# A change to a kernel

A Trainium2 kernel in Tile for eight cores. Each change is traced through the code before it is run; then its result is given, and at the end why.

## The inputs

From the reference program:

~~~python
D_MODEL = 1024
BATCH = 1
SEQ = 512
DEPTH = 2
CTX_LEN = 256
GRID_W = 64
N_MIXERS = 2
N_A_LAYERS = (DEPTH + N_MIXERS - 1) // N_MIXERS
N_B_LAYERS = DEPTH // N_MIXERS
DN_HEADS = 8
DN_HEAD_DIM = D_MODEL // DN_HEADS
DN_INNER = DN_HEADS * DN_HEAD_DIM
DN_CONV = 5
DN_CHUNK = 64
DN_PROJ = 4 * DN_INNER + 4 * DN_HEADS
DA_HEADS = 8
DA_HEAD_DIM = D_MODEL // (2 * DA_HEADS)
DA_INNER = 2 * DA_HEADS * DA_HEAD_DIM
DA_QBLOCK = 128
ROPE_BASE = 10000.0
PEER_HEADS = 8
PEER_NKEYS = 128
PEER_NEXPERTS = PEER_NKEYS * PEER_NKEYS
PEER_DKEY = 256
PEER_TOPK = 16
PEER_TOKBLOCK = 128
PEER_V_SCALE = 0.5
ADA_SCALE = 0.5
EPS = 1e-6
kernel_name = 'hybrid_deltanet_diffattn_peer_dit'
~~~

The reference program's inputs, by name, type and shape, before any split over the cores:

~~~text
x: bfloat16 [1, 512, 1024]
c: bfloat16 [1, 1024]
ctx: bfloat16 [1, 256, 1024]
c_ctx: bfloat16 [1024]
ada_w: bfloat16 [2, 1024, 6144]
ada_b: bfloat16 [2, 6144]
norm1_g: bfloat16 [2, 1024]
norm2_g: bfloat16 [2, 1024]
dn_w_in: bfloat16 [1, 1024, 4128]
dn_conv: bfloat16 [1, 5, 3072]
dn_a_log: bfloat16 [1, 2, 8]
dn_dt_bias: bfloat16 [1, 2, 8]
dn_norm_g: bfloat16 [1, 128]
dn_w_out: bfloat16 [1, 1024, 1024]
da_w_qkv: bfloat16 [1, 1024, 3072]
da_q_norm_g: bfloat16 [1, 64]
da_k_norm_g: bfloat16 [1, 64]
da_lambda: bfloat16 [1, 4, 64]
da_subln_g: bfloat16 [1, 128]
da_w_out: bfloat16 [1, 1024, 1024]
peer_wq: bfloat16 [2, 1024, 2048]
peer_keys: bfloat16 [2, 8, 2, 128, 128]
peer_u: bfloat16 [2, 16384, 1024]
peer_v: bfloat16 [2, 16384, 1024]
~~~

## The kernel

This version passes the check below. Parts that the changes do not touch are left out, as marked.

~~~python
import math
import numpy as np
import concourse.bass as bass
import concourse.tile as tile
from concourse import mybir
F32 = mybir.dt.float32
F32R = mybir.dt.float32r
BF = mybir.dt.bfloat16
F16 = mybir.dt.float16
I32 = mybir.dt.int32
U16 = mybir.dt.uint16
ACT = mybir.ActivationFunctionType
OP = mybir.AluOpType
AX = mybir.AxisListType
PSUM = bass.MemoryType.PSUM
GRP = [list(range(8))]
EPS = 1e-6
LINIT = 0.8 - 0.6 * math.exp(-0.3)
M8 = ("core_a", "core_b", "hbm")
def input_shard_spec():
    return {
        "ada_w": (None, None, M8),
        "ada_b": (None, M8),
        "dn_w_out": (None, None, None),
        "peer_wq": (None, None, M8),
        "peer_keys": (None, M8, None, None, None),
        "peer_u": (None, M8, None),
        "peer_v": (None, M8, None),
    }
def _consts():
    i = np.arange(128)
    r, c = i[:, None], i[None, :]
    b16 = (r // 16) == (c // 16)
    b32 = (r // 32) == (c // 32)
    b64 = (r // 64) == (c // 64)
    f = [
        r == c,
        r <= c,
        r >= c,
        -1.0 * (r > c),
        -1.0 * (r < c),
        b16,
        b32 & ~b16,
        b64 & ~b32,
        ~b64,
        np.broadcast_to(c, (128, 128)),
    ]
    f = np.stack([np.asarray(a, np.float32) for a in f], 1)
    quarter = 16
    inv = (10000.0 ** (-np.arange(quarter, dtype=np.float32) / quarter)).astype(np.float32)
    t = np.arange(512)
    rr = (t // 64).astype(np.float32)
    cc = (t % 64).astype(np.float32)
    ang = np.concatenate([rr[:, None] * inv, cc[:, None] * inv], -1)
    rope = np.stack([np.cos(ang), np.sin(ang)], 1).astype(np.float32)
    rope = rope.reshape(4, 128, 64).transpose(1, 0, 2).copy()
    return f, rope
def kernel(tc, ins, outs):
    nc = tc.nc
    V, S, P, T, Y = nc.vector, nc.scalar, nc.gpsimd, nc.tensor, nc.sync
    cnp, rnp = _consts()
    cst_d = nc.inline_tensor(cnp.reshape(128, 1280), name="cstf")
    rope_d = nc.inline_tensor(rnp.reshape(128, 256), name="ropef")
    iot_d = nc.inline_tensor(np.broadcast_to(np.tile(np.arange(128, dtype=np.int32), 2)[None], (128, 256)).copy(), name="ioti")
    pid = nc.partition_id()
    main = tc.tile_pool(name="main", bufs=1)
    mp = main.__enter__()
    def tl(shape, dt, name, pool=mp, **kw):
        return pool.tile(shape, dt, name=name, **kw)
    cst = tl([128, 10, 128], F32, "cst")
    Y.dma_start(out=cst[:], in_=cst_d[:, :].rearrange("p (a b) -> p a b", a=10))
    identf = cst[:, 0, :]
    identb = tl([128, 128], BF, "identb")
    identh = tl([128, 128], F16, "identh")
    iotah = tl([128, 128], F16, "iotah")
    V.tensor_copy(out=identb[:], in_=identf)
    V.tensor_copy(out=identh[:], in_=identf)
    V.tensor_copy(out=iotah[:], in_=cst[:, 9, :])
    iot = tl([128, 2, 128], I32, "iot")
    Y.dma_start(out=iot[:], in_=iot_d[:, :].rearrange("p (a b) -> p a b", a=2))
    epsc = tl([128, 1], F32, "epsc")
# ... lines 82 to 84 left out
    UT, VV = {}, {}
    h = tl([96, 1024], F32, "h")
    modc = tl([128, 8, 2, 6, 2], F32, "modc")
    modT = tl([128, 2, 2, 48], F32, "modT")
    gcol = tl([128, 32], F32, "gcol")
    cvw = tl([128, 15], F32, "cvw")
    def allgather(dst, src, pat):
        with tc.collective(replica_groups=GRP, shared_outs=[dst], sems=1) as cc:
            cc.remote_dma_broadcast_einops(dst, src, remote_sem=cc.sems[0], repeat=pat)
            cc.wait_inc(cc.sems[0], 16, acquire=[dst])
    def alltoall(dst, src, pat):
        with tc.collective(replica_groups=GRP, shared_outs=[dst], sems=1) as cc:
            cc.remote_dma_broadcast_einops(dst, src, remote_sem=cc.sems[0], rearrange=pat)
            cc.wait_inc(cc.sems[0], 16, acquire=[dst])
    def rstd_of(out, ssq, n, eps_ap):
        S.activation(out=out, in_=ssq, func=ACT.Sqrt, bias=eps_ap, scale=1.0 / n)
        V.reciprocal(out=out, in_=out)
    with tc.tile_pool(name="ada", bufs=1) as ap_, tc.tile_pool(name="adaps", bufs=1, space=PSUM) as pp:
        rows = tl([128, 128], BF, "rows", ap_)
        V.memset(rows[:], 0.0)
        Y.dma_start(out=rows[0:8, :], in_=ins["c"][:, :].rearrange("o (k p) -> (o k) p", p=128))
        Y.dma_start(out=rows[8:16, :], in_=ins["c_ctx"][:].rearrange("(k p) -> k p", p=128))
        Y.dma_start(out=rows[16:28, :], in_=ins["ada_b"][:, :].rearrange("l (j p) -> (l j) p", p=128))
        Y.dma_start(out=rows[28:44, :], in_=ins["norm1_g"][:, :].rearrange("l (j p) -> (l j) p", p=128))
        Y.dma_start(out=rows[44:60, :], in_=ins["norm2_g"][:, :].rearrange("l (j p) -> (l j) p", p=128))
        for s in range(3):
            Y.dma_start(out=rows[60 + 5 * s:65 + 5 * s, :], in_=ins["dn_conv"][0, :, bass.ds(pid * 128 + 1024 * s, 128)])
        aw = tl([128, 2, 8, 768], BF, "aw", ap_)
        for l in range(2):
# ... lines 114 to 117 left out
        V.tensor_copy(out=cb[:], in_=rps[:])
        V.tensor_copy(out=gcol[:], in_=cb[:, 28:60])
        V.tensor_copy(out=cvw[:], in_=cb[:, 60:75])
        sc = tl([128, 2, 8], F32, "sc", ap_)
        S.activation(out=sc[:], in_=cb[:, 0:16].rearrange("p (c k) -> p c k", c=2), func=ACT.Silu)
        sh = tl([128, 8, 2, 2], F16, "sh", ap_)
        V.tensor_copy(out=sh[:, :, 0, :], in_=sc[:].rearrange("p c k -> p k c"))
        V.tensor_tensor(out=sh[:, :, 1, :], in0=sc[:].rearrange("p c k -> p k c"), in1=sh[:, :, 0, :], op=OP.subtract)
# ... lines 126 to 134 left out
        V.tensor_copy(out=mtmp[:], in_=mps[:])
        V.tensor_tensor(out=mmv, in0=mtmp[:, :, 0:2], in1=mtmp[:, :, 2:4], op=OP.add)
        V.tensor_tensor(out=mmv, in0=mmv, in1=cb[:, 16:28].unsqueeze(2).to_broadcast([128, 12, 2]), op=OP.add)
        allgather(modc[:].rearrange("p r l j c -> p r (l j c)"), mm[:].rearrange("p l j c -> p (l j c)"), "R p f -> S p R f")
        for l in range(2):
            for c in range(2):
                V.tensor_copy(out=modT[:, l, c, :].rearrange("p (r j) -> p r j", r=8), in_=modc[:, :, l, :, c])
    def mvec(l, c, v, k):
        return modT[:, l, c, 8 * v + k: 8 * v + k + 1]
    gs = tl([128, 2, 2, 2, 8], F32, "gs")
    for l in range(2):
# ... lines 146 to 150 left out
    def gate_rows(l, v, pool, psp, name):
        g = tl([96, 1024], F32, name, pool)
        src = tl([128, 8, 96], F32, name + "s", pool, tag="gsrc")
        V.tensor_copy(out=src[:, :, 0:64], in_=modT[:, l, 0, 8 * v:8 * v + 8].unsqueeze(2).to_broadcast([128, 8, 64]))
        V.tensor_copy(out=src[:, :, 64:96], in_=modT[:, l, 1, 8 * v:8 * v + 8].unsqueeze(2).to_broadcast([128, 8, 32]))
        for hf in range(2):
            ps = tl([96, 512], F32, "grps", psp, bufs=1)
            for k in range(4):
                T.transpose(ps[:, k * 128:(k + 1) * 128], src[:, hf * 4 + k, :], identf)
            S.copy(out=g[:, hf * 512:(hf + 1) * 512], in_=ps[:])
        return g
    ogr = tl([128, 8, 96], F32R, "ogr")
    with tc.tile_pool(name="mx", bufs=1) as xp:
        zt = tl([128, 6, 132], F32, "zt", xp)
        cvT = tl([128, 3, 768], F32, "cvT", xp)
        mxw = tc.tile_pool(name="mxw", bufs=1)
# ... lines 167 to 169 left out
        aT = tl([128, 8, 768], F32R, "aT", xw)
        with tc.tile_pool(name="mxa", bufs=1) as xa, tc.tile_pool(name="mxap", bufs=4, space=PSUM) as pa:
# ... lines 172 to 182 left out
            xs = tl([128, 6, 1024], BF, "xs", xa)
            Y.dma_start(out=xs[:, 0:2, :], in_=ins["ctx"][0].rearrange("(n p) d -> p n d", p=128))
            Y.dma_start(out=xs[:, 2:6, :], in_=ins["x"][0].rearrange("(n p) d -> p n d", p=128))
            ssq = tl([128, 6], F32, "ssq", xa)
            junk = tl([128, 1024], F32, "junk", xa)
            for n in range(6):
                S.activation(out=junk[:], in_=xs[:, n, :], func=ACT.Square, accum_out=ssq[:, n:n + 1])
            rs = tl([128, 6], F32, "rs", xa)
            rstd_of(rs[:], ssq[:], 1024.0, epsc[:])
            xn = tl([128, 6, 1024], F32, "xn", xa)
            for n in range(6):
                V.tensor_scalar(out=xn[:, n, :], in0=xs[:, n, :], scalar1=rs[:, n:n + 1], scalar2=None, op0=OP.mult)
            for k in range(8):
                ps = tl([128, 512], F32, "tpx", pa)
                for n in range(4):
                    T.transpose(ps[:, n * 128:(n + 1) * 128], xn[:, 2 + n, k * 128:(k + 1) * 128], identf)
                V.tensor_scalar(out=aT[:, k, 256:768], in0=ps[:], scalar1=gs[:, 0, 0, 0, k:k + 1], scalar2=mvec(0, 0, 0, k), op0=OP.mult, op1=OP.add)
                ps2 = tl([128, 256], F32, "tpx2", pa)
                for n in range(2):
                    T.transpose(ps2[:, n * 128:(n + 1) * 128], xn[:, n, k * 128:(k + 1) * 128], identf)
                S.activation(out=aT[:, k, 0:256], in_=ps2[:], func=ACT.Identity, scale=gs[:, 0, 0, 1, k:k + 1], bias=mvec(0, 1, 0, k))
        pcv = tl([128, 3, 776], F32R, "pcv", xw)
        with tc.tile_pool(name="mxb", bufs=1) as xb, tc.tile_pool(name="mxbp", bufs=2, space=PSUM) as pb:
# ... lines 206 to 235 left out
        sz = tl([128, 6, 128], F32, "sz", xp)
        S.activation(out=sz[:], in_=zt[:, :, 0:128], func=ACT.Silu)
        qkv = tl([128, 6, 3, 128], F32, "qkv", xp)
        with tc.tile_pool(name="mxc", bufs=1) as xc, tc.tile_pool(name="mxcp", bufs=3, space=PSUM) as pc_:
# ... lines 240 to 274 left out
            G = tl([128, 12], F32, "G", xp)
            GT = tl([128, 12], F32, "GT", xp)
# ... lines 277 to 296 left out
        kT = tl([128, 6, 128], F32R, "kT", xp)
        qT = tl([128, 6, 128], F32R, "qT", xp)
        X = tl([128, 12, 128], F32R, "X", xp)
        vb = tl([128, 12, 128], F32R, "vb", xp)
        kbg = tl([128, 12, 128], F32R, "kbg", xp)
        kd = tl([128, 12, 128], F32R, "kd", xp)
        qdT = tl([128, 12, 128], F32R, "qdT", xp)
        nwT = tl([128, 12, 128], F32R, "nwT", xp)
        qkT = tl([128, 12, 128], F32R, "qkT", xp)
        with tc.tile_pool(name="mxd", bufs=1) as xd, tc.tile_pool(name="mxdp", bufs=6, space=PSUM) as pd:
            def bank():
                return pd.tile([128, 4, 128], F32, name="bk", tag="bk")
# ... lines 309 to 345 left out
            A = tl([128, 12, 128], F32, "A", xd)
# ... lines 347 to 355 left out
            N = tl([128, 12, 128], F32, "N", xd)
            for u0 in (0, 4, 8):
                ps = bank()
                for i in range(4):
                    T.transpose(ps[:, i, :], A[:, u0 + i, :], identf)
                S.copy(out=N[:, u0:u0 + 4, :], in_=ps[:])
            def masked(src, m, name):
                o = tl([128, 12, 128], F16, name, xd)
                V.tensor_tensor(out=o[:], in0=src[:], in1=cst[:, m, :].unsqueeze(1).to_broadcast([128, 12, 128]), op=OP.mult)
                return o
            Pk = masked(N, 5, "Pk")
            PT = masked(A, 5, "PT")
            Xh = tl([128, 12, 128], F16, "Xh", xd)
            XT = tl([128, 12, 128], F16, "XT", xd)
            V.tensor_tensor(out=Xh[:], in0=Pk[:], in1=cst[:, 0, :].unsqueeze(1).to_broadcast([128, 12, 128]), op=OP.add)
            V.tensor_tensor(out=XT[:], in0=PT[:], in1=cst[:, 0, :].unsqueeze(1).to_broadcast([128, 12, 128]), op=OP.add)
            def mm4(u0, lhs, rhs, acc=None):
                ps = bank()
                for i in range(4):
                    if acc is not None:
                        T.matmul(ps[:, i, :], identh[:], acc[:, u0 + i, :], start=True, stop=False)
                    T.matmul(ps[:, i, :], lhs[:, u0 + i, :], rhs[:, u0 + i, :], start=(acc is None), stop=True)
                return ps
# ... lines 379 to 394 left out
            for lv, m in enumerate((6, 7, 8)):
                LT = masked(A, m, f"LT{lv}")
# ... lines 397 to 414 left out
        oo = tl([128, 2, 6, 128], F32, "oo", xp)
        with tc.tile_pool(name="mxe", bufs=2) as xe, tc.tile_pool(name="mxep", bufs=2, space=PSUM) as pe:
            st = [None, None]
            order = [[0, 1, 2, 3, 4, 5], [1, 0, 5, 4, 3, 2]]
            for step in range(6):
                for d in range(2):
# ... lines 421 to 438 left out
                    op_ = tl([128, 128], F32, f"op{d}", pe)
# ... lines 440 to 443 left out
        ot = tl([128, 6, 128], F32, "ot", xp)
        V.tensor_tensor(out=ot[:], in0=oo[:, 0], in1=oo[:, 1], op=OP.add)
        with tc.tile_pool(name="mxf", bufs=1) as xf, tc.tile_pool(name="mxfp", bufs=2, space=PSUM) as pf:
# ... lines 447 to 468 left out
    def residual_and_norm(l, tn, mps_list, pool, psp, F, lo):
        g1 = gate_rows(l, 2, pool, psp, "g1")
        for hf in range(2):
            sl = slice(hf * 512, hf * 512 + 512)
            V.tensor_tensor(out=g1[0:tn, sl], in0=g1[0:tn, sl], in1=mps_list[hf][0:tn, :], op=OP.mult)
            V.tensor_tensor(out=h[0:tn, sl], in0=h[0:tn, sl], in1=g1[0:tn, sl], op=OP.add)
    def norm_transpose(l, w, tn, pool, psp, emit):
        junk = tl([96, 1024], F32, "njunk", pool)
        ss = tl([96, 1], F32, "nss", pool)
        S.activation(out=junk[0:tn, :], in_=h[0:tn, :], func=ACT.Square, accum_out=ss[0:tn, :])
        rr = tl([96, 1], F32, "nrr", pool)
        rstd_of(rr[0:tn, :], ss[0:tn, :], 1024.0, epsc[0:tn, :])
        V.tensor_scalar(out=junk[0:tn, :], in0=h[0:tn, :], scalar1=rr[0:tn, :], scalar2=None, op0=OP.mult)
        fT = tl([128, 8, tn], F32, "fT", pool)
        vs = 0 if w == 0 else 3
        for k in range(8):
            ps = tl([128, 96], F32, "ntp", psp)
            T.transpose(ps[:, 0:tn], junk[0:tn, k * 128:(k + 1) * 128], identf[0:tn, 0:tn])
            V.tensor_scalar(out=fT[:, k, 0:64], in0=ps[:, 0:64], scalar1=gs[:, l, w, 0, k:k + 1], scalar2=mvec(l, 0, vs, k), op0=OP.mult, op1=OP.add)
            if tn > 64:
                V.tensor_scalar(out=fT[:, k, 64:96], in0=ps[:, 64:96], scalar1=gs[:, l, w, 1, k:k + 1], scalar2=mvec(l, 1, vs, k), op0=OP.mult, op1=OP.add)
        return fT
    def load_peer_tables(l, pool, psp):
        for c in range(16):
            ut = tl([128, 1024], BF, "utmp", pool)
            Y.dma_start(out=ut[:], in_=ins["peer_u"][l, c * 128:(c + 1) * 128, :])
            ps = tl([128, 8, 128], BF, "utp", psp)
            for k in range(8):
                T.transpose(ps[:, k, :], ut[:, k * 128:(k + 1) * 128], identb[:])
            (V.tensor_copy if c % 2 else S.copy)(out=UT[l][:, c], in_=ps[:])
            Y.dma_start(out=VV[l][:, c, :], in_=ins["peer_v"][l, c * 128:(c + 1) * 128, :])
    def peer(l, tn):
        nj = tn // 16
        tabs = tc.tile_pool(name=f"tab{l}", bufs=1)
        tp = tabs.__enter__()
        UT[l] = tl([128, 16, 8, 128], BF, f"UT{l}", tp)
        VV[l] = tl([128, 16, 1024], BF, f"VV{l}", tp)
        with tc.tile_pool(name=f"ld{l}", bufs=3) as lp, tc.tile_pool(name=f"ldp{l}", bufs=2, space=PSUM) as lpp:
            load_peer_tables(l, lp, lpp)
        with tc.tile_pool(name=f"pr{l}", bufs=1) as pr:
            F = tl([128, 8, 8, tn], F16, "F", pr)
            act = tl([128, 16, nj, 8, 16], F16, "act", pr)
            Gr = tl([128, 8, 16, tn], F16, "Gr", pr)
            xk = tl([128, 3, tn], F16, "xk", pr)
            with tc.tile_pool(name=f"pa{l}", bufs=1) as pa, tc.tile_pool(name=f"pap{l}", bufs=2, space=PSUM) as pap:
                Flo = tl([128, 8, 8, tn], F16, "Flo", pa)
                fT = norm_transpose(l, 1, tn, pa, pap, None)
                fh = tl([128, 8, tn], F16, "fh", pa)
# ... lines 517 to 525 left out
                kTp = tl([128, 2, 128], BF, "kTp", pap, bufs=1)
# ... lines 527 to 530 left out
                qf = tl([128, 2, nj, 8, 16], F32, "qf", pa)
                for p in range(2):
                    for hf in range(2):
                        ps = tl([128, 4, tn], F32, "qps", pap)
# ... lines 535 to 540 left out
                for j in range(nj):
                    ps = tl([128, 2, 128], F32, "sps", pap)
# ... lines 543 to 551 left out
                ixi = tl([128, nj, 2, 16], I32, "ixi", pa)
# ... lines 553 to 586 left out
                Z = tl([128, nj], F32, "Z", pa)
# ... lines 588 to 608 left out
                snd = tl([16, 8, 3, nj, 16], F16, "snd", pa)
                for f in range(3):
                    ps = tl([16, nj, 128], F16, "xps", pap, bufs=1)
# ... lines 612 to 616 left out
            with tc.tile_pool(name=f"pb{l}", bufs=1) as pb, tc.tile_pool(name=f"pbp{l}", bufs=2, space=PSUM) as pbp:
                Gs = tl([128, 8, 16, tn], F16, "Gs", pb)
                for t0 in range(0, tn, 4):
                    ps = tl([128, 4, 128], F32, "gps", pbp)
                    for i in range(4):
                        t = t0 + i
                        At = tl([128, 128], F16, "At", pb, bufs=4)
                        Bt = tl([128, 128], F16, "Bt", pb, bufs=4)
# ... lines 625 to 627 left out
                    S.copy(out=Gs[:, :, :, t0:t0 + 4].rearrange("p s c t -> p t (s c)"), in_=ps[:])
                alltoall(Gr[:].rearrange("p r c t -> p r (c t)"), Gs[:].rearrange("p s c t -> p s (c t)"), "R p S f -> S p R f")
            with tc.tile_pool(name=f"pc{l}", bufs=1) as pc, tc.tile_pool(name=f"pcp{l}", bufs=3, space=PSUM) as pcp:
                for c in range(16):
                    for hf in range(2):
                        ps = tl([128, 4, tn], F32, "hps", pcp)
                        for k in range(8):
                            T.matmul(ps[:], UT[l][:, c, k, :], F[:, hf * 4:hf * 4 + 4, k, :], start=(k == 0), stop=(k == 7))
                        S.activation(out=act[:, c, :, hf * 4:hf * 4 + 4, :].rearrange("p j r a -> p r j a"), in_=ps[:].rearrange("p r (j a) -> p r j a", a=16), func=ACT.Gelu)
                for c in range(16):
                    V.tensor_tensor(out=act[:, c].rearrange("p j r a -> p r j a"), in0=act[:, c].rearrange("p j r a -> p r j a"),
                                    in1=Gr[:, :, c, :].rearrange("p r (j a) -> p r j a", a=16), op=OP.mult)
                ys = tl([128, nj, 1024], F16, "ys", pc)
                yo = tl([tn, 8, 1024], F16, "yo", pc)
                for j in range(nj):
                    for hf in range(2):
                        ps = tl([128, 512], F32, "yps", pcp)
                        for c in range(16):
                            T.matmul(ps[:], act[:, c, j].rearrange("p r a -> p (r a)"), VV[l][:, c, hf * 512:(hf + 1) * 512], start=(c == 0), stop=(c == 15))
                        (V.tensor_copy if hf else S.copy)(out=ys[:, j, hf * 512:(hf + 1) * 512], in_=ps[:])
                alltoall(yo[:], ys[:], "R (S a) j d -> S (j a) R d")
                g2 = gate_rows(l, 5, pc, pcp, "g2")
                for hf in range(2):
                    sl = slice(hf * 512, hf * 512 + 512)
                    ps = tl([tn, 512], F32, "hps", pcp)
                    for r in range(8):
                        T.matmul(ps[:], identh[0:tn, 0:tn], yo[:, r, sl], start=(r == 0), stop=(r == 7))
                    V.tensor_tensor(out=g2[0:tn, sl], in0=g2[0:tn, sl], in1=ps[:], op=OP.mult)
                    V.tensor_tensor(out=h[0:tn, sl], in0=h[0:tn, sl], in1=g2[0:tn, sl], op=OP.add)
        tabs.__exit__(None, None, None)
    with tc.tile_pool(name="t0", bufs=1) as t0, tc.tile_pool(name="t0p", bufs=2, space=PSUM) as t0p:
        hx = tl([96, 1024], BF, "hx", t0)
        Y.dma_start(out=hx[0:64, :], in_=ins["x"][0, bass.ds(pid * 64, 64), :])
        Y.dma_start(out=hx[64:96, :], in_=ins["ctx"][0, bass.ds(pid * 32, 32), :])
        V.tensor_copy(out=h[:], in_=hx[:])
        wob = tl([128, 8, 1024], BF, "wob", t0)
        Y.dma_start(out=wob[:], in_=ins["dn_w_out"][0].rearrange("(k p) f -> p k f", p=128))
# ... lines 665 to 667 left out
        for hf in range(2):
# ... lines 669 to 673 left out
    peer(0, 96)
    with tc.tile_pool(name="dx", bufs=1) as dx:
# ... lines 676 to 678 left out
        with tc.tile_pool(name="da", bufs=1) as da, tc.tile_pool(name="dap", bufs=2, space=PSUM) as dap:
# ... lines 680 to 742 left out
        with tc.tile_pool(name="db", bufs=2) as db, tc.tile_pool(name="dbp", bufs=2, space=PSUM) as dbp:
            kT1 = tl([128, 6, 128], F16, "kT1", dx)
            qT1 = tl([128, 4, 128], F16, "qT1", dx)
            for n in range(6):
                ps = tl([128, 2, 128], F16, "tqk", dbp)
# ... lines 748 to 768 left out
            for n in range(4):
# ... lines 770 to 803 left out
                pt = tl([128, 2, 128], F16, "tqk", dbp)
# ... lines 805 to 807 left out
        with tc.tile_pool(name="t1", bufs=1) as t1, tc.tile_pool(name="t1p", bufs=2, space=PSUM) as t1p:
# ... lines 809 to 817 left out
    peer(1, 64)
    with tc.tile_pool(name="of", bufs=1) as of:
        hb = tl([64, 1024], BF, "hb", of)
        V.tensor_copy(out=hb[:], in_=h[0:64, :])
        ho = tl([64, 8, 1024], BF, "ho", of)
        allgather(ho[:], hb[:], "R p f -> S p R f")
        Y.dma_start(out=outs[0][0].rearrange("(r p) d -> p r d", p=64), in_=ho[:])
    main.__exit__(None, None, None)
~~~

## The check

Each version is built for the chip and then run in the instruction-level simulator with its race detector on. The run must end, and the outputs must be finite and agree with the reference within bounds. A version can fail by a data race, a semaphore race, a deadlock, NaN or inf, wrong values, a read of memory that it has not written, or a refusal by the build. The simulator fills memory that was never written with NaN and refuses most reads of bytes that still belong to an earlier tile. Tile gives a tile its slot at its first write; tiles of one tag take their slots in the order in which the code first writes them, while other ready work may be reordered; a deadlock over slots is found when the kernel is built. The race detector takes semaphore waits and drains, with what follows from them, as order. Queue order serves between TensorE's matmuls and transposes, except in the row-tile case below; on another engine it does not order a compute instruction's write after an earlier compute instruction's read, whatever the distance. It also counts as data races, when nothing orders them, two engines on one PSUM bank and 32-partition quadrant, reads included; two matmuls from different row tiles of one tiling mode into one bank and quadrant; and two Pool instructions in which different Q7 cores both read or both write the same 16 partitions, the cores being counted from each operand's start partition. A wait on an engine's compute instruction covers its earlier compute instructions. Most reads of SBUF or PSUM bytes last written under another tensor's name are refused, padding included.

## Change 1, to the kernel above

~~~diff
--- before.py
+++ after.py
@@ -55,9 +55,12 @@
     rope = np.stack([np.cos(ang), np.sin(ang)], 1).astype(np.float32)
     rope = rope.reshape(4, 128, 64).transpose(1, 0, 2).copy()
     return f, rope
-def kernel(tc, ins, outs):
+def kernel(tc, ins, outs, dbg=None):
     nc = tc.nc
     V, S, P, T, Y = nc.vector, nc.scalar, nc.gpsimd, nc.tensor, nc.sync
+    def D(name, ap):
+        if dbg is not None:
+            dbg(nc, name, ap)
     cnp, rnp = _consts()
     cst_d = nc.inline_tensor(cnp.reshape(128, 1280), name="cstf")
     rope_d = nc.inline_tensor(rnp.reshape(128, 256), name="ropef")
@@ -83,6 +86,8 @@
     epsd = tl([128, 1], F32, "epsd")
     V.memset(epsd[:], EPS * 128.0)
     UT, VV = {}, {}
+    ldps = tc.tile_pool(name="ldps", bufs=1, space=PSUM)
+    lpp = ldps.__enter__()
     h = tl([96, 1024], F32, "h")
     modc = tl([128, 8, 2, 6, 2], F32, "modc")
     modT = tl([128, 2, 2, 48], F32, "modT")
@@ -109,7 +114,7 @@
         Y.dma_start(out=rows[44:60, :], in_=ins["norm2_g"][:, :].rearrange("l (j p) -> (l j) p", p=128))
         for s in range(3):
             Y.dma_start(out=rows[60 + 5 * s:65 + 5 * s, :], in_=ins["dn_conv"][0, :, bass.ds(pid * 128 + 1024 * s, 128)])
-        aw = tl([128, 2, 8, 768], BF, "aw", ap_)
+        aw = tl([128, 2, 8, 768], BF, "aw", mp, tag="VV")
         for l in range(2):
             Y.dma_start(out=aw[:, l], in_=ins["ada_w"][l].rearrange("(k p) f -> p k f", p=128))
         rps = tl([128, 128], BF, "rps", pp)
@@ -139,6 +144,7 @@
         for l in range(2):
             for c in range(2):
                 V.tensor_copy(out=modT[:, l, c, :].rearrange("p (r j) -> p r j", r=8), in_=modc[:, :, l, :, c])
+    D("modT", modT[:].rearrange("p l c t -> p (l c t)"))
     def mvec(l, c, v, k):
         return modT[:, l, c, 8 * v + k: 8 * v + k + 1]
     gs = tl([128, 2, 2, 2, 8], F32, "gs")
@@ -154,7 +160,7 @@
         V.tensor_copy(out=src[:, :, 0:64], in_=modT[:, l, 0, 8 * v:8 * v + 8].unsqueeze(2).to_broadcast([128, 8, 64]))
         V.tensor_copy(out=src[:, :, 64:96], in_=modT[:, l, 1, 8 * v:8 * v + 8].unsqueeze(2).to_broadcast([128, 8, 32]))
         for hf in range(2):
-            ps = tl([96, 512], F32, "grps", psp, bufs=1)
+            ps = tl([96, 512], F32, "grps", psp, tag="sm")
             for k in range(4):
                 T.transpose(ps[:, k * 128:(k + 1) * 128], src[:, hf * 4 + k, :], identf)
             S.copy(out=g[:, hf * 512:(hf + 1) * 512], in_=ps[:])
@@ -162,7 +168,11 @@
     ogr = tl([128, 8, 96], F32R, "ogr")
     with tc.tile_pool(name="mx", bufs=1) as xp:
         zt = tl([128, 6, 132], F32, "zt", xp)
-        cvT = tl([128, 3, 768], F32, "cvT", xp)
+        sz = tl([128, 6, 128], F32, "sz", xp)
+        qkv = tl([128, 6, 3, 128], F32, "qkv", xp)
+        mxv = tc.tile_pool(name="mxv", bufs=1)
+        xv = mxv.__enter__()
+        cvT = tl([128, 3, 768], F32, "cvT", xv)
         mxw = tc.tile_pool(name="mxw", bufs=1)
         xw = mxw.__enter__()
         wz = tl([128, 8, 132], F32R, "wz", xw)
@@ -180,27 +190,26 @@
             pv = nc.vector.partition_id()
             V.tensor_copy(out=wz[:, :, 128:132],
                           in_=wab[:].rearrange("p k (a h) -> p k a h", a=4)[:, :, :, bass.ds(pv, 1)].squeeze(3))
-            xs = tl([128, 6, 1024], BF, "xs", xa)
-            Y.dma_start(out=xs[:, 0:2, :], in_=ins["ctx"][0].rearrange("(n p) d -> p n d", p=128))
-            Y.dma_start(out=xs[:, 2:6, :], in_=ins["x"][0].rearrange("(n p) d -> p n d", p=128))
             ssq = tl([128, 6], F32, "ssq", xa)
-            junk = tl([128, 1024], F32, "junk", xa)
+            rs = tl([128, 6], F32, "rs", xa)
+            xnT = tl([128, 8, 768], F32, "xnT", mp, tag="UT")
             for n in range(6):
-                S.activation(out=junk[:], in_=xs[:, n, :], func=ACT.Square, accum_out=ssq[:, n:n + 1])
-            rs = tl([128, 6], F32, "rs", xa)
-            rstd_of(rs[:], ssq[:], 1024.0, epsc[:])
-            xn = tl([128, 6, 1024], F32, "xn", xa)
-            for n in range(6):
-                V.tensor_scalar(out=xn[:, n, :], in0=xs[:, n, :], scalar1=rs[:, n:n + 1], scalar2=None, op0=OP.mult)
+                xs = tl([128, 1024], BF, "xs", xa, bufs=3)
+                src = ins["ctx"][0, n * 128:(n + 1) * 128, :] if n < 2 else ins["x"][0, (n - 2) * 128:(n - 1) * 128, :]
+                Y.dma_start(out=xs[:], in_=src)
+                xn = tl([128, 1024], F32, "xn", xa, bufs=2)
+                S.activation(out=xn[:], in_=xs[:], func=ACT.Square, accum_out=ssq[:, n:n + 1])
+                rstd_of(rs[:, n:n + 1], ssq[:, n:n + 1], 1024.0, epsc[:])
+                V.tensor_scalar(out=xn[:], in0=xs[:], scalar1=rs[:, n:n + 1], scalar2=None, op0=OP.mult)
+                for hf in range(2):
+                    ps = tl([128, 4, 128], F32, "tpx", pa)
+                    for k in range(4):
+                        T.transpose(ps[:, k, :], xn[:, (hf * 4 + k) * 128:(hf * 4 + k + 1) * 128], identf)
+                    (V.tensor_copy if hf else S.copy)(out=xnT[:, hf * 4:hf * 4 + 4, n * 128:(n + 1) * 128], in_=ps[:])
             for k in range(8):
-                ps = tl([128, 512], F32, "tpx", pa)
-                for n in range(4):
-                    T.transpose(ps[:, n * 128:(n + 1) * 128], xn[:, 2 + n, k * 128:(k + 1) * 128], identf)
-                V.tensor_scalar(out=aT[:, k, 256:768], in0=ps[:], scalar1=gs[:, 0, 0, 0, k:k + 1], scalar2=mvec(0, 0, 0, k), op0=OP.mult, op1=OP.add)
-                ps2 = tl([128, 256], F32, "tpx2", pa)
-                for n in range(2):
-                    T.transpose(ps2[:, n * 128:(n + 1) * 128], xn[:, n, k * 128:(k + 1) * 128], identf)
-                S.activation(out=aT[:, k, 0:256], in_=ps2[:], func=ACT.Identity, scale=gs[:, 0, 0, 1, k:k + 1], bias=mvec(0, 1, 0, k))
+                V.tensor_scalar(out=aT[:, k, 256:768], in0=xnT[:, k, 256:768], scalar1=gs[:, 0, 0, 0, k:k + 1], scalar2=mvec(0, 0, 0, k), op0=OP.mult, op1=OP.add)
+                S.activation(out=aT[:, k, 0:256], in_=xnT[:, k, 0:256], func=ACT.Identity, scale=gs[:, 0, 0, 1, k:k + 1], bias=mvec(0, 1, 0, k))
+        D("aT", aT[:].bitcast(F32).rearrange("p k t -> p (k t)"))
         pcv = tl([128, 3, 776], F32R, "pcv", xw)
         with tc.tile_pool(name="mxb", bufs=1) as xb, tc.tile_pool(name="mxbp", bufs=2, space=PSUM) as pb:
             dg = tl([128, 15, 128], F32R, "dg", xb)
@@ -233,9 +242,9 @@
                 S.activation(out=cvT[:, s, 256:768], in_=pl[:], func=ACT.Silu)
                 S.activation(out=cvT[:, s, 0:256], in_=pc[:], func=ACT.Silu)
         mxw.__exit__(None, None, None)
-        sz = tl([128, 6, 128], F32, "sz", xp)
+        D("cvT", cvT[:].rearrange("p s t -> p (s t)"))
+        D("zt", zt[:].rearrange("p s t -> p (s t)"))
         S.activation(out=sz[:], in_=zt[:, :, 0:128], func=ACT.Silu)
-        qkv = tl([128, 6, 3, 128], F32, "qkv", xp)
         with tc.tile_pool(name="mxc", bufs=1) as xc, tc.tile_pool(name="mxcp", bufs=3, space=PSUM) as pc_:
             for n in range(6):
                 ps = tl([128, 3, 128], F32, "tq", pc_)
@@ -294,15 +303,19 @@
             S.activation(out=ld[:], in_=GT[:], func=ACT.Exp)
             beG = tl([128, 12], F32, "beG", xp)
             V.tensor_tensor(out=beG[:], in0=beta[:].rearrange("p d n -> p (d n)"), in1=eG[:], op=OP.mult)
-        kT = tl([128, 6, 128], F32R, "kT", xp)
-        qT = tl([128, 6, 128], F32R, "qT", xp)
-        X = tl([128, 12, 128], F32R, "X", xp)
-        vb = tl([128, 12, 128], F32R, "vb", xp)
-        kbg = tl([128, 12, 128], F32R, "kbg", xp)
-        kd = tl([128, 12, 128], F32R, "kd", xp)
-        qdT = tl([128, 12, 128], F32R, "qdT", xp)
-        nwT = tl([128, 12, 128], F32R, "nwT", xp)
-        qkT = tl([128, 12, 128], F32R, "qkT", xp)
+        D("G", G[:])
+        mxv.__exit__(None, None, None)
+        mxq = tc.tile_pool(name="mxq", bufs=1)
+        xq = mxq.__enter__()
+        kT = tl([128, 6, 128], F32R, "kT", xq)
+        qT = tl([128, 6, 128], F32R, "qT", xq)
+        X = tl([128, 12, 128], F32R, "X", xq)
+        vb = tl([128, 12, 128], F32R, "vb", xq)
+        kbg = tl([128, 12, 128], F32R, "kbg", xq)
+        kd = tl([128, 12, 128], F32R, "kd", xq)
+        qdT = tl([128, 12, 128], F32R, "qdT", xq)
+        nwT = tl([128, 12, 128], F32R, "nwT", xq)
+        qkT = tl([128, 12, 128], F32R, "qkT", xq)
         with tc.tile_pool(name="mxd", bufs=1) as xd, tc.tile_pool(name="mxdp", bufs=6, space=PSUM) as pd:
             def bank():
                 return pd.tile([128, 4, 128], F32, name="bk", tag="bk")
@@ -343,7 +356,7 @@
                 for n in range(3):
                     T.matmul(ps[:, n, :], kT[:, n0 + n, :], qT[:, n0 + n, :], start=True, stop=True)
                 V.tensor_copy(out=kq[:, n0:n0 + 3, :], in_=ps[:, 0:3, :])
-            A = tl([128, 12, 128], F32, "A", xd)
+            A = tl([128, 12, 128], F16, "A", xd)
             for d in range(2):
                 sl = slice(6 * d, 6 * d + 6)
                 tmp = tl([128, 6, 128], F32, "Etmp", xd)
@@ -353,20 +366,19 @@
                 for n in range(6):
                     u = 6 * d + n
                     V.scalar_tensor_tensor(out=A[:, u, :], in0=kk[:, n, :], scalar=beta[:, d, n:n + 1], in1=Es[:, u, :], op0=OP.mult, op1=OP.mult)
-            N = tl([128, 12, 128], F32, "N", xd)
+            Pk = tl([128, 12, 128], F16, "Pk", xd, tag="P2", bufs=2)
             for u0 in (0, 4, 8):
-                ps = bank()
+                ps = pd.tile([128, 4, 128], F16, name="bkh", tag="bk")
                 for i in range(4):
-                    T.transpose(ps[:, i, :], A[:, u0 + i, :], identf)
-                S.copy(out=N[:, u0:u0 + 4, :], in_=ps[:])
-            def masked(src, m, name):
-                o = tl([128, 12, 128], F16, name, xd)
+                    T.transpose(ps[:, i, :], A[:, u0 + i, :], identh[:])
+                V.tensor_tensor(out=Pk[:, u0:u0 + 4, :], in0=ps[:], in1=cst[:, 5, :].unsqueeze(1).to_broadcast([128, 4, 128]), op=OP.mult)
+            def masked(src, m, name, tag, bufs):
+                o = tl([128, 12, 128], F16, name, xd, tag=tag, bufs=bufs)
                 V.tensor_tensor(out=o[:], in0=src[:], in1=cst[:, m, :].unsqueeze(1).to_broadcast([128, 12, 128]), op=OP.mult)
                 return o
-            Pk = masked(N, 5, "Pk")
-            PT = masked(A, 5, "PT")
-            Xh = tl([128, 12, 128], F16, "Xh", xd)
-            XT = tl([128, 12, 128], F16, "XT", xd)
+            PT = masked(A, 5, "PT", "P2T", 2)
+            Xh = tl([128, 12, 128], F16, "Xh", xd, tag="Xn", bufs=2)
+            XT = tl([128, 12, 128], F16, "XT", xd, tag="XTn", bufs=2)
             V.tensor_tensor(out=Xh[:], in0=Pk[:], in1=cst[:, 0, :].unsqueeze(1).to_broadcast([128, 12, 128]), op=OP.add)
             V.tensor_tensor(out=XT[:], in0=PT[:], in1=cst[:, 0, :].unsqueeze(1).to_broadcast([128, 12, 128]), op=OP.add)
             def mm4(u0, lhs, rhs, acc=None):
@@ -393,7 +405,7 @@
                     S.copy(out=XTn[:, sl, :], in_=ps[:])
                 Pk, PT, Xh, XT = P2, P2T, Xn, XTn
             for lv, m in enumerate((6, 7, 8)):
-                LT = masked(A, m, f"LT{lv}")
+                LT = masked(A, m, f"LT{lv}", "LT", 1)
                 W1 = tl([128, 12, 128], F16, f"W1_{lv}", xd, tag="W1")
                 Xn = X if lv == 2 else tl([128, 12, 128], F16, f"Xm_{lv}", xd, tag="Xn", bufs=2)
                 XTn = None if lv == 2 else tl([128, 12, 128], F16, f"XTm_{lv}", xd, tag="XTn", bufs=2)
@@ -412,7 +424,10 @@
                 for i in range(4):
                     T.matmul(ps[:, i, :], kbg[:, u0 + i, :], X[:, u0 + i, :], start=True, stop=True)
                 S.activation(out=nwT[:, u0:u0 + 4, :], in_=ps[:], func=ACT.Copy, scale=-1.0)
-        oo = tl([128, 2, 6, 128], F32, "oo", xp)
+        D("X", X[:].bitcast(F32).rearrange("p u t -> p (u t)"))
+        mxo = tc.tile_pool(name="mxo", bufs=1)
+        xo = mxo.__enter__()
+        oo = tl([128, 2, 6, 128], F32, "oo", xo)
         with tc.tile_pool(name="mxe", bufs=2) as xe, tc.tile_pool(name="mxep", bufs=2, space=PSUM) as pe:
             st = [None, None]
             order = [[0, 1, 2, 3, 4, 5], [1, 0, 5, 4, 3, 2]]
@@ -436,13 +451,14 @@
                         else:
                             V.scalar_tensor_tensor(out=sn[:], in0=s[:].bitcast(F32), scalar=ld[:, u:u + 1], in1=sp[:], op0=OP.mult, op1=OP.add)
                         st[d] = sn
-                    op_ = tl([128, 128], F32, f"op{d}", pe)
+                    op_ = tl([128, 128], F32, f"op{d}", pe, bufs=1)
                     if s is not None:
                         T.matmul(op_[:], qdT[:, u, :], s[:], start=True, stop=False)
                     T.matmul(op_[:], qkT[:, u, :], dl[:], start=(s is None), stop=True)
                     S.copy(out=oo[:, d, n, :], in_=op_[:])
-        ot = tl([128, 6, 128], F32, "ot", xp)
+        ot = tl([128, 6, 128], F32, "ot", xo)
         V.tensor_tensor(out=ot[:], in0=oo[:, 0], in1=oo[:, 1], op=OP.add)
+        D("ot", ot[:].rearrange("p u t -> p (u t)"))
         with tc.tile_pool(name="mxf", bufs=1) as xf, tc.tile_pool(name="mxfp", bufs=2, space=PSUM) as pf:
             ng = tl([128, 128], BF, "ng", xf)
             Y.dma_start(out=ng[:], in_=ins["dn_norm_g"][0].partition_broadcast(128))
@@ -466,6 +482,8 @@
                 T.transpose(ps[:, n, :], og[:, 2 + n, :], identf)
             V.tensor_copy(out=ogT[:, :, 0:64], in_=ps[:].rearrange("p n (s t) -> p (n s) t", t=64))
             alltoall(ogr[:], ogT[:], "R p S f -> S p R f")
+        mxo.__exit__(None, None, None)
+        mxq.__exit__(None, None, None)
     def residual_and_norm(l, tn, mps_list, pool, psp, F, lo):
         g1 = gate_rows(l, 2, pool, psp, "g1")
         for hf in range(2):
@@ -473,46 +491,47 @@
             V.tensor_tensor(out=g1[0:tn, sl], in0=g1[0:tn, sl], in1=mps_list[hf][0:tn, :], op=OP.mult)
             V.tensor_tensor(out=h[0:tn, sl], in0=h[0:tn, sl], in1=g1[0:tn, sl], op=OP.add)
     def norm_transpose(l, w, tn, pool, psp, emit):
-        junk = tl([96, 1024], F32, "njunk", pool)
+        junk = tl([96, 1024], F32, "njunk", pool, tag="g2")
         ss = tl([96, 1], F32, "nss", pool)
         S.activation(out=junk[0:tn, :], in_=h[0:tn, :], func=ACT.Square, accum_out=ss[0:tn, :])
         rr = tl([96, 1], F32, "nrr", pool)
         rstd_of(rr[0:tn, :], ss[0:tn, :], 1024.0, epsc[0:tn, :])
         V.tensor_scalar(out=junk[0:tn, :], in0=h[0:tn, :], scalar1=rr[0:tn, :], scalar2=None, op0=OP.mult)
-        fT = tl([128, 8, tn], F32, "fT", pool)
+        fT = tl([128, 8, tn], F32, "fT", pool, tag="gsrc")
         vs = 0 if w == 0 else 3
         for k in range(8):
-            ps = tl([128, 96], F32, "ntp", psp)
+            ps = tl([128, 96], F32, "ntp", psp, tag="sm")
             T.transpose(ps[:, 0:tn], junk[0:tn, k * 128:(k + 1) * 128], identf[0:tn, 0:tn])
             V.tensor_scalar(out=fT[:, k, 0:64], in0=ps[:, 0:64], scalar1=gs[:, l, w, 0, k:k + 1], scalar2=mvec(l, 0, vs, k), op0=OP.mult, op1=OP.add)
             if tn > 64:
                 V.tensor_scalar(out=fT[:, k, 64:96], in0=ps[:, 64:96], scalar1=gs[:, l, w, 1, k:k + 1], scalar2=mvec(l, 1, vs, k), op0=OP.mult, op1=OP.add)
         return fT
-    def load_peer_tables(l, pool, psp):
+    def load_peer_tables(l):
+        UT[l] = tl([128, 16, 8, 128], BF, f"UT{l}", mp, tag="UT")
+        VV[l] = tl([128, 16, 1024], BF, f"VV{l}", mp, tag="VV")
         for c in range(16):
-            ut = tl([128, 1024], BF, "utmp", pool)
+            ut = tl([128, 1024], BF, "utmp", mp, bufs=2)
             Y.dma_start(out=ut[:], in_=ins["peer_u"][l, c * 128:(c + 1) * 128, :])
-            ps = tl([128, 8, 128], BF, "utp", psp)
+            ps = tl([128, 8, 128], BF, "utp", lpp)
             for k in range(8):
                 T.transpose(ps[:, k, :], ut[:, k * 128:(k + 1) * 128], identb[:])
             (V.tensor_copy if c % 2 else S.copy)(out=UT[l][:, c], in_=ps[:])
             Y.dma_start(out=VV[l][:, c, :], in_=ins["peer_v"][l, c * 128:(c + 1) * 128, :])
     def peer(l, tn):
         nj = tn // 16
-        tabs = tc.tile_pool(name=f"tab{l}", bufs=1)
-        tp = tabs.__enter__()
-        UT[l] = tl([128, 16, 8, 128], BF, f"UT{l}", tp)
-        VV[l] = tl([128, 16, 1024], BF, f"VV{l}", tp)
-        with tc.tile_pool(name=f"ld{l}", bufs=3) as lp, tc.tile_pool(name=f"ldp{l}", bufs=2, space=PSUM) as lpp:
-            load_peer_tables(l, lp, lpp)
-        with tc.tile_pool(name=f"pr{l}", bufs=1) as pr:
+        nh = nj // 2
+        th = tn // 2
+        with tc.tile_pool(name=f"pr{l}", bufs=1) as pr, tc.tile_pool(name=f"prp{l}", bufs=2, space=PSUM) as prp:
+            pa = pb = pc = pr
+            pap = pbp = pcp = prp
             F = tl([128, 8, 8, tn], F16, "F", pr)
             act = tl([128, 16, nj, 8, 16], F16, "act", pr)
-            Gr = tl([128, 8, 16, tn], F16, "Gr", pr)
+            Gr = [tl([128, 8, 16, th], F16, f"Gr{i}", pr, tag=f"Gr{i}") for i in range(2)]
             xk = tl([128, 3, tn], F16, "xk", pr)
-            with tc.tile_pool(name=f"pa{l}", bufs=1) as pa, tc.tile_pool(name=f"pap{l}", bufs=2, space=PSUM) as pap:
+            if True:
                 Flo = tl([128, 8, 8, tn], F16, "Flo", pa)
                 fT = norm_transpose(l, 1, tn, pa, pap, None)
+                D(f"fT{l}", fT[:].rearrange("p k t -> p (k t)"))
                 fh = tl([128, 8, tn], F16, "fh", pa)
                 fl = tl([128, 8, tn], F16, "fl", pa)
                 V.tensor_copy(out=fh[:], in_=fT[:])
@@ -523,15 +542,15 @@
                 Y.dma_start(out=wq[:], in_=ins["peer_wq"][l].rearrange("(k p) f -> p k f", p=128))
                 kb = tl([128, 2, 128], BF, "kb", pa)
                 Y.dma_start(out=kb[:], in_=ins["peer_keys"][l, 0].rearrange("a n d -> n a d"))
-                kTp = tl([128, 2, 128], BF, "kTp", pap, bufs=1)
+                kTp = tl([128, 2, 128], BF, "kTp", pap, tag="sm")
                 for p in range(2):
                     T.transpose(kTp[:, p, :], kb[:, p, :], identb[:])
                 kTf = tl([128, 2, 128], F32, "kTf", pa)
                 V.tensor_copy(out=kTf[:], in_=kTp[:])
-                qf = tl([128, 2, nj, 8, 16], F32, "qf", pa)
+                qf = tl([128, 2, nj, 8, 16], F32, "qf", pa, tag="Gs")
                 for p in range(2):
                     for hf in range(2):
-                        ps = tl([128, 4, tn], F32, "qps", pap)
+                        ps = tl([128, 4, tn], F32, "qps", pap, tag="hps")
                         for k in range(8):
                             for i, src in enumerate((F, Flo)):
                                 T.matmul(ps[:], wq[:, k, p * 128:(p + 1) * 128], src[:, hf * 4:hf * 4 + 4, k, :],
@@ -539,7 +558,7 @@
                         S.copy(out=qf[:, p, :, hf * 4:hf * 4 + 4, :].rearrange("p j r a -> p r j a"), in_=ps[:].rearrange("p r (j a) -> p r j a", a=16))
                 top = tl([128, nj, 2, 16], F32, "top", pa)
                 for j in range(nj):
-                    ps = tl([128, 2, 128], F32, "sps", pap)
+                    ps = tl([128, 2, 128], F32, "sps", pap, tag="sm")
                     for p in range(2):
                         T.matmul(ps[:, p, :], qf[:, p, j].rearrange("p r a -> p (r a)"), kTf[:, p, :], start=True, stop=True)
                     sp = tl([128, 2, 128], F32, "sp", pa, bufs=2)
@@ -549,6 +568,7 @@
                         V.max(out=top[:, j, p, 0:8], in_=sp[:, p, :])
                         V.match_replace(out=sp[:, p, :], in_to_replace=top[:, j, p, 0:8], in_values=sp[:, p, :], imm_value=-3e38)
                         V.max(out=top[:, j, p, 8:16], in_=sp[:, p, :])
+                D(f"top{l}", top[:].rearrange("p j a k -> p (j a k)"))
                 ixi = tl([128, nj, 2, 16], I32, "ixi", pa)
                 V.tensor_scalar(out=ixi[:], in0=top[:].bitcast(I32), scalar1=127, scalar2=None, op0=OP.bitwise_and)
                 ixf = tl([128, nj, 2, 16], F32, "ixf", pa)
@@ -606,55 +626,62 @@
                 V.tensor_scalar(out=xt[:, 0], in0=iu[:, 0], scalar1=-1.0, scalar2=None, op0=OP.add)
                 V.tensor_copy(out=xt[:, 1], in_=iu[:, 1])
                 V.tensor_copy(out=xt[:, 2], in_=sg[:, :, :, 0])
-                snd = tl([16, 8, 3, nj, 16], F16, "snd", pa)
+                snd = tl([16, 8, 3, nj, 16], F16, "snd", pa, tag="wq")
                 for f in range(3):
-                    ps = tl([16, nj, 128], F16, "xps", pap, bufs=1)
+                    ps = tl([16, nj, 128], F16, "xps", pap, tag="sm")
                     for j in range(nj):
                         T.transpose(ps[:, j, :], xt[:, f, j, :], identh[:])
                     for j in range(nj):
                         S.copy(out=snd[:, :, f, j, :], in_=ps[:, j, :].rearrange("p (s a) -> p s a", s=8))
                 alltoall(xk[:].rearrange("p f t -> p (f t)"), snd[:].rearrange("p s f j a -> p s (f j a)"), "R p S f -> S (R p) f")
-            with tc.tile_pool(name=f"pb{l}", bufs=1) as pb, tc.tile_pool(name=f"pbp{l}", bufs=2, space=PSUM) as pbp:
-                Gs = tl([128, 8, 16, tn], F16, "Gs", pb)
-                for t0 in range(0, tn, 4):
-                    ps = tl([128, 4, 128], F32, "gps", pbp)
+                D(f"xk{l}", xk[:].rearrange("p f t -> p (f t)"))
+            sel2 = tl([128, 2, tn], F16, "sel2", pr)
+            V.memset(sel2[:], 0.0)
+            for hv in range(2):
+                V.tensor_copy(out=sel2[0:th, hv, hv * th:(hv + 1) * th], in_=identh[0:th, 0:th])
+            for hv in range(2):
+                Gs = tl([128, 8, 16, th], F16, "Gs", pr)
+                for t0 in range(hv * th, (hv + 1) * th, 4):
+                    ps = tl([128, 4, 128], F32, "gps", prp, bufs=1)
                     for i in range(4):
                         t = t0 + i
-                        At = tl([128, 128], F16, "At", pb, bufs=4)
-                        Bt = tl([128, 128], F16, "Bt", pb, bufs=4)
+                        At = tl([128, 128], F16, "At", pr, bufs=8)
+                        Bt = tl([128, 128], F16, "Bt", pr, bufs=8)
                         V.tensor_scalar(out=At[:], in0=iotah[:], scalar1=xk[:, 1, t:t + 1], scalar2=None, op0=OP.is_equal)
                         V.tensor_scalar(out=Bt[:], in0=iotah[:], scalar1=xk[:, 0, t:t + 1], scalar2=xk[:, 2, t:t + 1], op0=OP.is_equal, op1=OP.mult)
                         T.matmul(ps[:, i, :], At[:], Bt[:], start=True, stop=True)
-                    S.copy(out=Gs[:, :, :, t0:t0 + 4].rearrange("p s c t -> p t (s c)"), in_=ps[:])
-                alltoall(Gr[:].rearrange("p r c t -> p r (c t)"), Gs[:].rearrange("p s c t -> p s (c t)"), "R p S f -> S p R f")
-            with tc.tile_pool(name=f"pc{l}", bufs=1) as pc, tc.tile_pool(name=f"pcp{l}", bufs=3, space=PSUM) as pcp:
+                    tt = t0 - hv * th
+                    S.copy(out=Gs[:, :, :, tt:tt + 4].rearrange("p s c t -> p t (s c)"), in_=ps[:])
+                alltoall(Gr[hv][:].rearrange("p r c t -> p r (c t)"), Gs[:].rearrange("p s c t -> p s (c t)"), "R p S f -> S p R f")
+            for c in range(16):
+                for hf in range(2):
+                    ps = tl([128, 4, tn], F32, "hps", prp)
+                    for k in range(8):
+                        T.matmul(ps[:], UT[l][:, c, k, :], F[:, hf * 4:hf * 4 + 4, k, :], start=(k == 0), stop=(k == 7))
+                    S.activation(out=act[:, c, :, hf * 4:hf * 4 + 4, :].rearrange("p j r a -> p r j a"), in_=ps[:].rearrange("p r (j a) -> p r j a", a=16), func=ACT.Gelu)
+            yo = [tl([th, 8, 1024], F16, f"yo{i}", pr, tag=f"Gr{i}") for i in range(2)]
+            g2 = gate_rows(l, 5, pr, prp, "g2")
+            for hv in range(2):
+                js = slice(hv * nh, (hv + 1) * nh)
                 for c in range(16):
+                    av = act[:, c, js].rearrange("p j r a -> p r j a")
+                    V.tensor_tensor(out=av, in0=av, in1=Gr[hv][:, :, c, :].rearrange("p r (j a) -> p r j a", a=16), op=OP.mult)
+                ys = tl([128, nh, 1024], F16, "ys", pr, tag=("F" if hv == 0 else "Flo"))
+                for j in range(nh):
                     for hf in range(2):
-                        ps = tl([128, 4, tn], F32, "hps", pcp)
-                        for k in range(8):
-                            T.matmul(ps[:], UT[l][:, c, k, :], F[:, hf * 4:hf * 4 + 4, k, :], start=(k == 0), stop=(k == 7))
-                        S.activation(out=act[:, c, :, hf * 4:hf * 4 + 4, :].rearrange("p j r a -> p r j a"), in_=ps[:].rearrange("p r (j a) -> p r j a", a=16), func=ACT.Gelu)
-                for c in range(16):
-                    V.tensor_tensor(out=act[:, c].rearrange("p j r a -> p r j a"), in0=act[:, c].rearrange("p j r a -> p r j a"),
-                                    in1=Gr[:, :, c, :].rearrange("p r (j a) -> p r j a", a=16), op=OP.mult)
-                ys = tl([128, nj, 1024], F16, "ys", pc)
-                yo = tl([tn, 8, 1024], F16, "yo", pc)
-                for j in range(nj):
-                    for hf in range(2):
-                        ps = tl([128, 512], F32, "yps", pcp)
+                        ps = tl([128, 512], F32, "yps", prp)
                         for c in range(16):
-                            T.matmul(ps[:], act[:, c, j].rearrange("p r a -> p (r a)"), VV[l][:, c, hf * 512:(hf + 1) * 512], start=(c == 0), stop=(c == 15))
+                            T.matmul(ps[:], act[:, c, hv * nh + j].rearrange("p r a -> p (r a)"), VV[l][:, c, hf * 512:(hf + 1) * 512], start=(c == 0), stop=(c == 15))
                         (V.tensor_copy if hf else S.copy)(out=ys[:, j, hf * 512:(hf + 1) * 512], in_=ps[:])
-                alltoall(yo[:], ys[:], "R (S a) j d -> S (j a) R d")
-                g2 = gate_rows(l, 5, pc, pcp, "g2")
-                for hf in range(2):
-                    sl = slice(hf * 512, hf * 512 + 512)
-                    ps = tl([tn, 512], F32, "hps", pcp)
-                    for r in range(8):
-                        T.matmul(ps[:], identh[0:tn, 0:tn], yo[:, r, sl], start=(r == 0), stop=(r == 7))
-                    V.tensor_tensor(out=g2[0:tn, sl], in0=g2[0:tn, sl], in1=ps[:], op=OP.mult)
-                    V.tensor_tensor(out=h[0:tn, sl], in0=h[0:tn, sl], in1=g2[0:tn, sl], op=OP.add)
-        tabs.__exit__(None, None, None)
+                alltoall(yo[hv][:], ys[:], "R (S a) j d -> S (j a) R d")
+            for hf in range(2):
+                sl = slice(hf * 512, hf * 512 + 512)
+                ps = tl([tn, 512], F32, "yps", prp)
+                for r in range(8):
+                    for hv in range(2):
+                        T.matmul(ps[:], sel2[0:th, hv, 0:tn], yo[hv][:, r, sl], start=(r == 0 and hv == 0), stop=(r == 7 and hv == 1))
+                V.tensor_tensor(out=g2[0:tn, sl], in0=g2[0:tn, sl], in1=ps[:], op=OP.mult)
+                V.tensor_tensor(out=h[0:tn, sl], in0=h[0:tn, sl], in1=g2[0:tn, sl], op=OP.add)
     with tc.tile_pool(name="t0", bufs=1) as t0, tc.tile_pool(name="t0p", bufs=2, space=PSUM) as t0p:
         hx = tl([96, 1024], BF, "hx", t0)
         Y.dma_start(out=hx[0:64, :], in_=ins["x"][0, bass.ds(pid * 64, 64), :])
@@ -671,7 +698,10 @@
                 T.matmul(ps[:], ogr[:, r, :], wor[:, r, hf * 512:(hf + 1) * 512], start=(r == 0), stop=(r == 7))
             ml.append(ps)
         residual_and_norm(0, 96, ml, t0, t0p, None, None)
+        D("h0", h[:])
+    load_peer_tables(0)
     peer(0, 96)
+    D("h1", h[:])
     with tc.tile_pool(name="dx", bufs=1) as dx:
         A1 = tl([128, 8, 8, 96], F16, "A1", dx)
         qk = tl([128, 6, 4, 64], F16, "qk", dx)
@@ -744,7 +774,7 @@
             kT1 = tl([128, 6, 128], F16, "kT1", dx)
             qT1 = tl([128, 4, 128], F16, "qT1", dx)
             for n in range(6):
-                ps = tl([128, 2, 128], F16, "tqk", dbp)
+                ps = tl([128, 2, 128], F16, "tqk", dbp, bufs=1)
                 T.transpose(ps[:, 0, :], qk[:, n, 2:4, :].rearrange("p a b -> p (a b)"), identh[:])
                 V.tensor_copy(out=kT1[:, n, :], in_=ps[:, 0, :])
                 if n >= 2:
@@ -801,7 +831,7 @@
                 rstd_of(orr[:], oss[:], 128.0, epsc[:])
                 og1 = tl([128, 128], F16, "og1", db)
                 V.scalar_tensor_tensor(out=og1[:], in0=po[:], scalar=orr[:], in1=sgf[:], op0=OP.mult, op1=OP.mult)
-                pt = tl([128, 2, 128], F16, "tqk", dbp)
+                pt = tl([128, 2, 128], F16, "tqk", dbp, bufs=1)
                 T.transpose(pt[:, 0, :], og1[:], identh[:])
                 V.tensor_copy(out=ogT1[:, 2 * n:2 * n + 2, :], in_=pt[:, 0, :].rearrange("p (s t) -> p s t", t=64))
             alltoall(ogr1[:], ogT1[:], "R p S f -> S p R f")
@@ -815,6 +845,8 @@
                     T.matmul(ps[:], ogr1[:, r, :], wo1[:, r, hf * 512:(hf + 1) * 512], start=(r == 0), stop=(r == 7))
                 ml.append(ps)
             residual_and_norm(1, 64, ml, t1, t1p, None, None)
+    D("h2", h[:])
+    load_peer_tables(1)
     peer(1, 64)
     with tc.tile_pool(name="of", bufs=1) as of:
         hb = tl([64, 1024], BF, "hb", of)
@@ -822,4 +854,5 @@
         ho = tl([64, 8, 1024], BF, "ho", of)
         allgather(ho[:], hb[:], "R p f -> S p R f")
         Y.dma_start(out=outs[0][0].rearrange("(r p) d -> p r d", p=64), in_=ho[:])
+    ldps.__exit__(None, None, None)
     main.__exit__(None, None, None)
~~~

### Trace

1. The diff, in order.
- `kernel` gains `dbg=None`, and `D` does nothing when it is None.
- `ldps` takes one PSUM bank (tag utp, bufs 1) for the whole kernel.
- `aw` moves to `mp` tag VV. `xnT` takes `mp` tag UT.
- grps moves to tag sm with the pool's bufs.
- Mixer: `sz` and `qkv` are allocated earlier, and `cvT` moves to pool mxv. Normalisation is streamed through xs (3), xn (2) and `xnT`.
- `kT` through `qkT` move to mxq, and `oo`/`ot` to mxo.
- `A` becomes F16, `N` goes, and `Pk` is masked straight out of PSUM. `Pk`, `PT`, `Xh`, `XT` and the `LT` tiles now get the tags P2, P2T, Xn, XTn and LT.
- `op{d}` and tqk drop to one buffer.
- Peer tables live in `mp`, and all peer phases share pr and prp. `Gr`, `yo`, `Gs` and `ys` are split by token half, and `sel2` joins the halves.

2. PSUM in `peer`. Is 16 KiB exceeded? prp has sm 2, hps 2, yps 2 and gps 1, which is 7, and utp makes 8. The largest tiles are `[128, 512]` F32 = 2048 B, hps `[128,4,96]` F32 = 1536 B, and utp `[128,8,128]` BF = 2048 B, each one bank. Could omitted peer lines hold another PSUM tag? The old pap already had ntp 2, kTp 1, qps 2, sps 2 and xps 1 = 8, so it had no room for one. Eight banks fit exactly.

3. PSUM elsewhere with utp resident. mxdp has 6, plus 1 is 7; `bkh` shares tag bk at 1024 B. mxap had tpx and tpx2 at 4 each; tpx2 is gone, giving 5 on the printed lines. mxep and dbp each lose buffers where the old totals were full. The PSUM tags of mxbp, mxcp and dap are partly left out, so those totals cannot be formed.

4. Streamed normalisation. For n=0, src is `ctx` rows 0:128; for n=2, `x` rows 0:128; for n=5, `x` rows 384:512. The Square writes `xn` and fills `ssq[:, n:n+1]`, then `rstd_of` fills column n of `rs`, then VectorE overwrites `xn` from `xs`. The read of `rs` is of a written column. Eight transposes land in two banks, and half hf goes to `xnT[:, 4hf:4hf+4, n*128:...]`. After n=5 all 768 columns of 8 k are written, and `aT` reads 256:768 and 0:256 under the same name. Same values as before.

5. Tag UT holds `xnT` (24576 B), then `UT0` and `UT1` (32768 B). VV holds `aw` (24576 B), then `VV0` and `VV1`. Can `UT0` overwrite `xnT` early? The slot is given at `UT0`'s first write, after `xnT`'s accessors release it, and `load_peer_tables(0)` comes after the mixer in code. `UT1` follows the last hps matmul of `peer(0)`, and none of `xnT`'s reads depends on `UT0`. No cycle.

6. Inverse block. Does F16 `A` change results? `A` was only masked to F16 on printed lines, by 0 or 1, so rounding earlier gives the same number. An F16 transpose against `identh` moves values unchanged into an F16 PSUM tile. The Trainium skill's PSUM page pairs 2-byte transpose outputs into words; runs of 128 at even starts keep each element at its own address. VectorE then reads PSUM as its one PSUM input, with `cst` in SBUF, and writes SBUF: legal. `u0` = 0, 4, 8 covers all 12 units of `Pk`.

7. Tags P2 and Xn with two slots. `Pk` takes slot 0, the next `P2` slot 1, and the one after needs `Pk` released, whose readers precede it. `Xh`, `Xn` and `Xm_0` rotate likewise. LT has one slot, and LT1's write waits for the LT0 matmuls, which do not depend on LT1. Lines 379 to 394 are left out, so the tags there are not visible.

8. Pool order: mxw exits, then mxv; mxq is entered, then mxo; mxo exits, then mxq. Nesting stays last-in first-out. `cvT` is needed after mxv only if an omitted line reads it; the printed uses end earlier.

9. Token halves with tn=96: th=48, nh=3. hv=0 runs t0 = 0..44, hv=1 runs 48..92, and `tt` = 0..44 both times. So 12 groups of four fill every column of `Gs`. `Gr[hv]` is read with j local 0..2 against `act[:, c, js]`, where js is 0:3 and 3:6. For tn=64: th=32, nh=2, eight groups. Indices agree.

10. `Gr0` is shared by `Gr[0]` (12288 B) and `yo[0]` (16384 B). May a peer write `yo[0]` while this core still reads `Gr[0]`? `yo[0]` is a `shared_outs` target first written by the collective, after the sixteen multiplies that read `Gr[0]`. The slot is released only by those reads, and collectives signal readiness to peers. `yo[1]` does the same behind the hv=1 multiplies. Closed.

11. `ys` for hv=0 reuses tag F (6144 of 12288 B), and all hps matmuls reading `F` come earlier in code. hv=1 uses Flo, read only by the query matmuls. `snd` (4608 B) reuses wq after those matmuls. Both `Gs` halves use one slot, the second waiting on the first send. `qf` precedes both. g2/njunk and gsrc/fT are also sequential.

12. The join. `sel2` is zeroed whole, then row t of half hv gets a one at column hv*48+t. With K=48 and M=96, the sum over 16 matmuls places half 0 in rows 0:48 and half 1 in 48:96. Only the first has start, r=0 and hv=0. Every lhsT starts at partition 0, so no second row tile enters the bank. `yo[hv]` partitions 0:48 are all written by `S (j a)`. The zeros multiply only finite written values.

13. SBUF in `peer(0)`.
- `mp`: 16128 B of small tiles and constants, plus UT 32768, VV 32768 and utmp 4096 = 85760.
- pr, visible: F 12288, act 24576, Gr0/Gr1 32768, xk 576, Flo 12288, g2 4096, gsrc 3072, fh and fl 3072, wq 4608, kb 512, kTf 1024, Gs 12288, top 768, sp 2048, ixi/ixf 1536, sel2 384, At and Bt 4096, with about 1.5 KB of small ones; about 121.5 KB in all.
- Together about 207,200 of about 212,800 B.

Lines 553 to 586 hold further tiles of unknown size and tags, so the true total cannot be formed. This is the thinnest margin.

14. Forecast. Indices, slot orders and operands all close on printed lines. The riskiest new access is the remote write of `yo[hv]` into the slot of `Gr[hv]`, closed by the release after the multiplies and by the collective's readiness. The remaining risk is a space refusal in `peer(0)`, which rests on lines left out. A pass is the likelier outcome.

Verdict before the run: it passes the check (chance of passing: 64 in 100).

### Result

The version was refused by the build.

~~~text
ValueError: Not enough space for pool "pr0" with 124.90625 kb per partition, max_allocated=0 in MemoryType.SB. There was 124.09375 kb per partition left
Pool allocated at kernel.py:524
~~~

## Trying a fix

The message concerns space for one pool: `pr0` asks 124.90625 kb per partition and 124.09375 kb are left, so 0.8125 kb, or 832 bytes, are missing. The 124.09375 kb is 127,072 of about 212,800 bytes, which leaves about 85,700 to `mp`, close to the 85,760 of step 13. The pool itself is 127,904 bytes; step 13 counted about 121,500. The difference likely lies in tiles of left-out lines, now that `pa = pb = pc = pr` keeps every phase's tags side by side. The change also raised `At` and `Bt` from 4 buffers to 8: 16 tiles of 256 bytes, 2,048 more than before. A repair must free at least 832 bytes while keeping the shared pool. Six buffers each free 1,024 and still exceed the old depth, with no lifetime altered; the other large tags are single-buffered or hold data in use.

~~~diff
--- before.py
+++ after.py
@@ -646,6 +646,6 @@
                     for i in range(4):
                         t = t0 + i
-                        At = tl([128, 128], F16, "At", pr, bufs=8)
-                        Bt = tl([128, 128], F16, "Bt", pr, bufs=8)
+                        At = tl([128, 128], F16, "At", pr, bufs=6)
+                        Bt = tl([128, 128], F16, "Bt", pr, bufs=6)
                         V.tensor_scalar(out=At[:], in0=iotah[:], scalar1=xk[:, 1, t:t + 1], scalar2=None, op0=OP.is_equal)
                         V.tensor_scalar(out=Bt[:], in0=iotah[:], scalar1=xk[:, 0, t:t + 1], scalar2=xk[:, 2, t:t + 1], op0=OP.is_equal, op1=OP.mult)
~~~

The pool falls by 1,024 bytes to 123.90625 kb, 192 bytes under the space left, and `pr1` is smaller. Each `At` and `Bt` is read only by its own matmul, so six slots rotate without a cycle. The remaining risk is a fault that the refusal hid: the pools of the attention phase now stand beside the resident tables in `mp`, and their sizes are partly left out, as are some PSUM totals. A pass is likelier than not. Chance of passing: 75 in 100.

The patched version passed the check.

The run confirms that 1,024 bytes suffice and that no second fault stood behind the refusal; the patched version was not run on a chip. It cures the fault and gives up two of the eight `At` and `Bt` buffers each. The try guessed at left-out lines for the rest of the pool. "Every phase's tags side by side" is too wide: `qf` and `Gs` share `tag="Gs"`. `sp` with `bufs=2` was another place to save.

## Why change 1 failed

A pool's tags are all resident while it is open, so it needs the sum over its tags of `bufs` times the largest tile. The message gives this total for `pr0`, not the rule itself; the Trainium skill's SBUF page gives about 208 KiB usable per partition. Before the change `pa0`, `pb0` and `pc0` closed in turn, `ld0` closed with `utmp` before `pr0` opened, and `At` and `Bt` had four buffers. UT and VV were resident beside `pr0` then too.

On a chip. The build refuses this version, so no program exists and nothing reaches a chip.

The trace in hindsight. Step 13 went to the right place, and step 14 named a space refusal in `peer(0)` as the remaining risk, yet forecast a pass. The tiles that step 13 lists add up to 120,000 bytes, about 121,500 with the allowance for small ones, where `pr0` really takes 124.90625 × 1024 = 127,904.

The printed code gave a warning, though not the total. The margin was about 5,600 bytes of about 212,800, against a visible sum that omitted the tiles made on the lines left out around `Z`, of which the names `iu` and `xt` appear in context. Only "about 1.5 KB of small ones" was allowed for them, without a count. By the message, the tiles not listed take about 7,900 bytes. `xt` is a small part of that: `T.transpose(ps[:, j, :], xt[:, f, j, :], identh[:])` writes 16 partitions, so `xt` carries three fields of `nj` by 16 F16, 576 bytes for `nj` of 6. The full shapes of the others are not printed, so the printed lines could not settle the total, and a margin that thin did not support a forecast of a pass.

To carry over. When a change merges pools that used to close in turn, or deepens a tag's `bufs`, add up the resulting pool in bytes, giving each tile known only from its uses the size those uses demand. Compare that with what resident pools leave of the roughly 208 KiB per partition.
